# A change to a kernel

A Trainium2 kernel in raw Bass. Each change is traced through the code before it is run; then its result is given, and at the end why.

## The inputs

From the reference program:

~~~python
D_MODEL = 1024
BATCH = 1
SEQ = 512
DEPTH = 1
CHUNK = 64
SB_BLOCK = 128
SB_HEADS = 8
SB_HEAD_DIM = 64
SB_WIDTH = SB_HEADS * SB_HEAD_DIM
RET_HEADS = 8
RET_QK_DIM = 64
RET_V_DIM = 128
RET_QK_WIDTH = RET_HEADS * RET_QK_DIM
RET_V_WIDTH = RET_HEADS * RET_V_DIM
IN_COLS = 3 * SB_WIDTH + 2 * RET_QK_WIDTH + 2 * RET_V_WIDTH
N_BRANCHES = 2
ROPE_BASE = 10000.0
N_GROUPS = 4
EXPERTS_PER_GROUP = 4
N_EXPERTS = N_GROUPS * EXPERTS_PER_GROUP
TOP_K_IN_GROUP = 2
D_FF_EXPERT = 512
EPS = 1e-6
HEAD_DIM = 64
MIX_WIDTH = D_MODEL
N_HEADS_A = (MIX_WIDTH // 2) // HEAD_DIM
N_HEADS_B = (MIX_WIDTH // 2) // HEAD_DIM
D_NOPE = HEAD_DIM
D_ROPE = HEAD_DIM // 2
KV_RANK = 2 * HEAD_DIM
V_DIM = HEAD_DIM
IDX_HEADS = 8
IDX_DIM = HEAD_DIM
TOPK_MAX = 256
Q_BLOCK = 128
DILATED_PATTERNS = ((128, 1), (512, 4), (2048, 16))
CROSS_HEADS = 4
CROSS_HEAD_DIM = D_MODEL // CROSS_HEADS
MEM_TOKENS = 256
D_FF = 4 * D_MODEL
ROPE_THETA = 10000.0
NORM_EPS = 1e-6
_drawn_inputs = setup_inputs
def setup_inputs(seed=0):
    out = dict(first_inputs(seed))
    for name, value in second_inputs(seed + 1).items():
        if name != "x":
            out[name + "_2"] = value
    return out
def setup_inputs(seed=0):
    import zlib
    import numpy as np
    out = dict(_drawn_inputs(seed))
    spreads = {}
    factors = {'b_gate': 3.686,
     'ret_norm_g': 3.066,
     'b_group_router': 3.861,
     'b_expert_router': 4.508,
     'norm_mix_g_2': 3.004,
     'kv_norm_g_2': 8.0,
     'norm_cross_g_2': 8.0,
     'norm_mem_g_2': 8.0,
     'norm_mlp_g_2': 9.664,
     'norm_final_g_2': 7.425}
    for name, (base, spread) in spreads.items():
        noise = np.random.default_rng([zlib.crc32(name.encode()), seed]).standard_normal(out[name].shape)
        drawn = base * np.exp(spread * noise) if base else spread * noise
        out[name] = __import__('jax').numpy.asarray(drawn.astype(out[name].dtype))
    for name, factor in factors.items():
        out[name] = (out[name] * factor).astype(out[name].dtype)
    return out
~~~

## The kernel

This version passes the check below. Parts that the changes do not touch are left out, as marked.

~~~python
import numpy as np
import concourse.bass as bass
from concourse import mybir
F32 = mybir.dt.float32
FR = mybir.dt.float32r
I32 = mybir.dt.int32
U32 = mybir.dt.uint32
ACT = mybir.ActivationFunctionType
ALU = mybir.AluOpType
AX = mybir.AxisListType
P = 128
D = 1024
S = 512
KT = D // P
TB = S // P
HEADS = 8
HD = 64
RV = 128
NG, NE = 4, 16
# ... lines 20 to 30 left out
MOE_RING = 12
MOE_AHEAD = 4
PAIRS = NE // 2
SEG = {512: 0, 384: 512, 128: 896, 256: 1024}
SPAN = 1280
COLS = {}
# ... lines 37 to 59 left out
def build(nc, d, stop=None):
# ... lines 61 to 63 left out
    def sem(name):
        global COUNT
        COUNT+=1
        return nc.alloc_semaphore(name)
# ... lines 68 to 79 left out
    before = at("before", 130, [P, P])
# ... lines 81 to 95 left out
    def load_chunk(sp, c, i=0):
# ... lines 97 to 101 left out
    def split_hi(act, c, tiles_before, i=0, ti=0):
# ... lines 103 to 107 left out
        act.activation(w_hi[c % RING][:, :], raw[c % RING][:, :], ACT.Copy).then_inc(hi_ready, 1)
# ... lines 109 to 125 left out
    def dense_sync(sp, name, after=None):
# ... lines 127 to 134 left out
    def dense_pool(pool, name, after=None, between=None):
# ... lines 136 to 212 left out
    n_squared, n_added, n_summed, n_rooted, n_inverted, n_scaled, n_high, n_low = (
        sem("norm_" + x) for x in ("squared", "added", "summed", "rooted", "inverted", "scaled", "high", "low"))
    norms = {"sums": 0, "all": 0, "split": 0}
    class Norm:
# ... lines 217 to 264 left out
        def act_split(self, act):
            if self.hi is not None:
                for kt in range(KT):
                    act.wait_ge(n_scaled, KT * self.a + kt + 1)
                    act.activation(self.hi[:, kt, :], self.y[kt % 3][:, :], ACT.Copy).then_inc(n_high, 1)
# ... lines 270 to 275 left out
        def add_square(self, dve, kt):
# ... lines 277 to 282 left out
            dve.tensor_tensor(self.sum[:, :], a[:, :], b[:, :], ALU.add).then_inc(n_added, 1)
        def vector_invert(self, dve):
            dve.wait_ge(n_rooted, self.u + 1)
            dve.reciprocal(self.rstd[:, :], self.rms[:, :]).then_inc(n_inverted, 1)
        def vector_split(self, dve, ready=None):
# ... lines 288 to 311 left out
    def link(dve, ins):
        steps["dve"] += 1
        ins.then_inc(dve_step, 1)
        dve.wait_ge(dve_step, steps["dve"])
    def add_residual(dve, name, norm=None):
        t0 = FIRST_TILE[name]
        dve.wait_ge(bank_free, t0 + 4)
        for t in range(KT):
            dve.wait_ge(tile_done, t0 + t + 1)
            dve.tensor_tensor(res[:, t, :], res[:, t, :], psum[:, (t0 + t) % 4, :], ALU.add).then_inc(bank_free, 1)
# ... lines 322 to 345 left out
    with nc.Block() as block:
# ... lines 347 to 372 left out
        def _(act):
# ... lines 374 to 378 left out
            dense_act(act, "sb_q", lambda e, i, j, bank: e.activation(
                sb_q[:, j, :], psum[:, bank, :], ACT.Copy, scale=HD ** -0.5).then_inc(bank_free, 1))
            dense_act(act, "sb_k", lambda e, i, j, bank: e.activation(
                sb_k[:, j, :], psum[:, bank, :], ACT.Copy).then_inc(bank_free, 1))
# ... lines 383 to 394 left out
    Z = [flat[:, 1536 * b:1536 * b + SPAN] for b in range(2)]
    z_done, log1p_steps, l_done, lm_done, c_done, w_done, wm_done, y_done, y_high, y_low = (
        sem("sb_" + n) for n in ("scores", "log1p_steps", "softplus", "masked", "logs", "weights",
# ... lines 398 to 401 left out
    with nc.Block() as block:
        @block.tensor
        def _(pe):
            pe.wait_ge(bank_free, FIRST_TILE["gate_sb"] + 4)
            def scores(h):
# ... lines 407 to 414 left out
            def logs(h):
                pe.wait_ge(lm_done, h + 1)
                for j in range(TB):
                    o, n = span(j)
                    mm = pe.matmul(Z[h % 2][:, o:o + n], neg_tri[:, :], za[h % 2][:, o:o + n],
                                   start=False, stop=True, skip_group_check=True)
                    for j2 in range(j + 1, TB):
                        o2, n2 = span(j2)
                        mm = pe.matmul(Z[h % 2][:, o + n - n2:o + n], neg_ones[:, :], za[h % 2][:, o2:o2 + n2],
# ... lines 424 to 435 left out
            scores(0)
            for h in range(HEADS):
                if h + 1 < HEADS:
                    scores(h + 1)
# ... lines 440 to 444 left out
        def _(dve):
            def softplus(h):
                dve.wait_ge(log1p_steps, 3 * h + 3)
                dve.scalar_tensor_tensor(out=za[h % 2][:, :], in0=Z[h % 2], scalar=0.0, in1=za[h % 2][:, :],
                                         op0=ALU.max, op1=ALU.add).then_inc(l_done, 1)
# ... lines 450 to 459 left out
        def _(act):
            def log1p(h):
# ... lines 462 to 464 left out
                act.activation(za[h % 2][:, :], Z[h % 2], ACT.Abs).then_inc(log1p_steps, 1)
                act.wait_ge(log1p_steps, 3 * h + 1)
                act.activation(za[h % 2][:, :], za[h % 2][:, :], ACT.Exp, scale=-1.0).then_inc(log1p_steps, 1)
                act.wait_ge(log1p_steps, 3 * h + 2)
                act.activation(za[h % 2][:, :], za[h % 2][:, :], ACT.Ln, bias=1.0).then_inc(log1p_steps, 1)
            def weights(h):
# ... lines 471 to 473 left out
                act.activation(zw[h % 2][:, :], Z[h % 2], ACT.Exp).then_inc(w_done, 1)
            def high(p):
                act.wait_ge(y_done, 2 * p + 2)
                act.activation(y_hi[:, p, :], psum[:, 6 + p % 2, :], ACT.Copy).then_inc(y_high, 1)
# ... lines 478 to 487 left out
        def _(pool):
            def mask(buf, done):
                for j in range(TB):
                    o, _ = span(j)
                    ins = pool.affine_select(out=buf[:, o:o + P], in_=buf[:, o:o + P], compare_op=ALU.is_gt, fill=0.0,
                                             base=0, pattern=[[1, P]], channel_multiplier=-1)
                ins.then_inc(done, 1)
# ... lines 495 to 508 left out
    class Rotary:
# ... lines 510 to 542 left out
        def pool(self, pool, name, q, narrow_out=None):
            t = self.t[(self.first[name] + q) % 2]
            pool.wait_ge(bank_free, FIRST_TILE[name] + 2 * q + 2 + 4)
            if narrow_out is not None:
                pool.tensor_tensor(narrow_out, t[0][:, :], t[1][:, :], ALU.add).then_inc(rotated, 2)
            else:
                pool.tensor_tensor(t[0][:, :], t[0][:, :], t[1][:, :], ALU.subtract).then_inc(rotated, 1)
                pool.tensor_tensor(t[2][:, :], t[2][:, :], t[3][:, :], ALU.add).then_inc(rotated, 1)
        def move(self, sp, name, out, q, heads=4):
# ... lines 552 to 567 left out
    def gate_scalar(act):
        dense_act(act, "gate_sb", lambda e, i, j, bank: e.activation(
            gate[:, bass.ds(4 * i + j, 1), :], psum[:, bank:bank + 1, :], ACT.Sigmoid,
            bias=cols[:, bass.ds(4 * i + j + COLS["bgate"], 1)]).then_inc(bank_free, 1))
        for name in ("sb_out", "ret_q", "ret_k"):
            dense_act(act, name)
        dense_act(act, "ret_v", lambda e, i, j, bank: e.activation(
            ret_v[:, j % 4, bass.ds(512 * i + 256 * (j // 4), 256)], psum[:, bank, 0:256], ACT.Copy)
# ... lines 576 to 590 left out
    prod = [at(f"ret_prod{b}", 176 + 5 * b, [P, SPAN]) for b in range(2)]
# ... lines 592 to 595 left out
    rs_done, rp_done, rv_done, rc_done, rsq_done, rm_done, rr_done, ri_done, ry_done = (
        sem("ret_" + n) for n in ("scores", "decayed", "values", "copied", "squared", "summed", "rooted", "inverted",
                                  "normed"))
# ... lines 599 to 605 left out
    def retention_tensor(pe):
        rot1.wait(pe, "ret_k", 1)
        pe.wait_ge(bank_free, FIRST_TILE["ret_g"] + 4)
        def scores(h):
# ... lines 610 to 612 left out
            for j in range(TB):
                o, n = span(j)
                mm = pe.matmul(Z[h % 2][:, o:o + n], ret_k[r:r + HD, h // 2, j * P:(j + 1) * P],
# ... lines 616 to 630 left out
        scores(0)
        for h in range(HEADS):
            if h + 1 < HEADS:
                scores(h + 1)
# ... lines 635 to 638 left out
    def retention_vector(dve):
        def decayed(h):
# ... lines 641 to 644 left out
            for j in range(TB):
                o, n = span(j)
                ins = dve.tensor_tensor(prod[h % 2][:, o:o + n], Z[h % 2][:, o:o + n], dec[h % 2][:, 0:n], ALU.mult)
            ins.then_inc(rp_done, 1)
        def norm(h):
            dve.wait_ge(rr_done, h + 1)
            dve.reciprocal(rq[2][h % 2][:, :], rq[1][h % 2][:, :]).then_inc(ri_done, 1)
# ... lines 652 to 660 left out
    def retention_scalar(act):
        for h in range(HEADS + 1):
            if h < HEADS:
                act.wait_ge(rv_done, h + 1)
                act.activation(ret_y[:, h, :], psum[:, 6 + h % 2, :], ACT.Copy).then_inc(rc_done, 1)
# ... lines 666 to 668 left out
            if h >= 1:
# ... lines 670 to 673 left out
                act.activation(rq[1][g % 2][:, :], psum[:, 6 + g % 2, :], ACT.Sqrt, scale=1.0 / RV, bias=col("eps"))\
# ... lines 675 to 684 left out
    norm_mem = Norm("norm_mem", mem, "mem", 184, n_tok=MEM, hi=m_high, lo=m_low, bank=7, rstd_kb=140, y_kb=141)
# ... lines 686 to 696 left out
    def mix_scalar(act):
        t0, c0 = FIRST_TILE["ret_g"], FIRST_CHUNK["ret_g"]
        norm_mem.act_sum(act, lambda e, kt: e.wait_ge(mem_landed, 16), root=False)
        def high(t):
            act.wait_ge(g_mul, t + 1)
            act.activation(y_hi[:, t, :], g_tmp[t % 4][:, :], ACT.Copy).then_inc(g_hi, 1)
# ... lines 703 to 713 left out
        dense_act(act, "gate_ret", lambda e, i, j, bank: e.activation(
            gate2[:, bass.ds(4 * i + j, 1), :], psum[:, bank:bank + 1, :], ACT.Sigmoid,
            bias=cols[:, bass.ds(4 * i + j + COLS["bgate"] + KT, 1)]).then_inc(bank_free, 1))
        norm_mem.act_root(act)
        t0, c0 = FIRST_TILE["ret_out"], FIRST_CHUNK["ret_out"]
        for t in range(KT):
            act.wait_ge(m_add, t + 1)
            act.activation(x_hi[:, t, :], mix[:, t, :], ACT.Copy).then_inc(m_hi, 1)
# ... lines 722 to 724 left out
    def mix_vector(dve):
# ... lines 726 to 744 left out
        for t in range(KT):
# ... lines 746 to 751 left out
            dve.tensor_tensor(mix[:, t, :], mix[:, t, :], m_tmp[t % 4][:, :], ALU.add).then_inc(m_add, 1)
# ... lines 753 to 813 left out
    b_router, ranks, dest = small("bias", [P, NR]), small("ranks", [P, 36]), small("dest", [P, 2, TB], I32)
# ... lines 815 to 827 left out
    empty = small("empty", [P, LISTS], I32)
    r_in, lg_done, tr_done, tr_read, hn_stored, gdif_done, gexp_done, edif_done, eexp_done, both_done, rank_done, \
        slot_done, slots_zero, slots_full, list_landed = (sem("route_" + n) for n in (
            "in", "logits", "transposed", "rows_read", "rows_stored", "gdif", "gexp", "edif", "eexp", "both", "ranks",
            "slots", "zero", "full", "landed"))
# ... lines 833 to 839 stand in the diff
        pool.tensor_copy(token_col[b][:, :], list_tokens[:, bass.ds(2 * n + b, 1)]).then_inc(col_done, 1)
        pool.wait_ge(col_done, 4 * n + b + 1)
        pool.sem_inc(wait_seen, 1)
        pool.indirect_dma_start(
# ... lines 844 to 853 left out
    with nc.Block() as block:
        @block.sync
        def _(sp):
            for t, n in ((w_router, "w_router"), (b_router, "b_router"), (ranks, "ranks"), (dest, "dest"), (empty, "empty")):
                sp.dma_start(t[tuple([slice(None)] * len(t.shape))], d[n]).then_inc(r_in, 16)
            sp.wait_ge(r_in, 80)
# ... lines 860 to 866 stand in the diff
            sp.wait_ge(bank_free, FIRST_TILE["v_mem"] + KT + 4)
            sp.dma_start(kc_rows, kc_out[:, :, :]).then_inc(kv_moved, 16)
            sp.dma_start(vc_rows, vc_out[:, :, :]).then_inc(kv_moved, 16)
        @block.tensor
# ... lines 871 to 904 left out
        def _(act):
            def rows(q):
                for half in range(2):
# ... lines 908 to 910 left out
                    act.activation(hn_tok[q % 2][:, half * 512:(half + 1) * 512], psum[:, 4 + half, :], ACT.Copy)\
# ... lines 912 to 916 left out
            dense_act(act, "k_mem", lambda e, i, j, bank: e.activation(
                kc_out[:, 4 * i + j, :], psum[:, bank, 0:MEM], ACT.Copy).then_inc(bank_free, 1), between=lambda: rows(0))
# ... lines 919 to 925 left out
            dense_act(act, "v_mem", lambda e, i, j, bank: e.activation(
                vc_out[:, j % 2, bass.ds(512 * i + 256 * (j // 2), 256)], psum[:, bank, 0:256], ACT.Copy)
# ... lines 928 to 930 left out
        def _(dve):
            def first_best(values, top, eq, order, otop, one, nth, n):
                link(dve, dve.tensor_reduce(top, values, AX.X, ALU.max))
                link(dve, dve.tensor_tensor(eq[:, :, :], values, wide(top, [P, TB, n], 2), ALU.is_equal))
                link(dve, dve.tensor_tensor(order[:, :, :], eq[:, :, :], wide(nth, [P, TB, n], 1), ALU.mult))
                link(dve, dve.tensor_reduce(otop[:, :], order[:, :, :], AX.X, ALU.max))
# ... lines 937 to 941 left out
            link(dve, dve.tensor_tensor(lg[:, :, :], psum[:, 6, 0:TB * NR].rearrange("p (q n) -> p q n", n=NR), wide(b_router[:, :], [P, TB, NR], 1), ALU.add))
# ... lines 943 to 945 left out
            link(dve, dve.tensor_scalar(gpen[:, :, :], goh[:, :, :], BIG, -BIG, ALU.mult, ALU.add))
# ... lines 947 to 950 left out
            for q in range(TB):
                ins = dve.tensor_tensor(ml4[:, q], ml4[:, q], wide(gpen[:, q, :], [P, NG, 4], 2), ALU.add)
            link(dve, ins)
            first_best(ml[:, :, :], best[:, 0, :], eeq, eord, etop, eoh[:, 0], ranks[:, NG:NG + NE], NE)
            link(dve, dve.scalar_tensor_tensor(out=ml[:, :, :], in0=eoh[:, 0], scalar=-2 * BIG, in1=ml[:, :, :],
                                               op0=ALU.mult, op1=ALU.add))
            first_best(ml[:, :, :], best[:, 1, :], eeq, eord, etop, eoh[:, 1], ranks[:, NG:NG + NE], NE)
            dve.tensor_tensor(edif[:, :], best[:, 1, :], best[:, 0, :], ALU.subtract).then_inc(edif_done, 1)
            dve.tensor_tensor(both[:, :, :], eoh[:, 0], eoh[:, 1], ALU.add).then_inc(both_done, 1)
            for k in range(2):
                ins = dve.tensor_tensor(pick[:, k], eoh[:, k], wide(ranks[:, NG + NE:NG + 2 * NE], [P, TB, NE], 1), ALU.mult)
            link(dve, ins)
            for k in range(2):
                ins = dve.tensor_reduce(eid[:, k, :], pick[:, k], AX.X, ALU.add)
            link(dve, ins)
            dve.wait_ge(rank_done, 1)
            for k in range(2):
                ins = dve.tensor_tensor(pick[:, k], psum[:, 6, 0:TB * NE].rearrange("p (q e) -> p q e", e=NE),
                                        eoh[:, k], ALU.mult)
            link(dve, ins)
            for k in range(2):
                ins = dve.tensor_reduce(rank[:, k, :], pick[:, k], AX.X, ALU.add)
            link(dve, ins)
            link(dve, dve.tensor_scalar(w1[:, :, :], rank[:, :, :], float(P), None, ALU.is_ge))
            for n in (2, 3):
                src, dst = (w1, window) if n == 2 else (window, w1)
                link(dve, dve.scalar_tensor_tensor(out=dst[:, :, :], in0=rank[:, :, :], scalar=float(n * P),
                                                   in1=src[:, :, :], op0=ALU.is_ge, op1=ALU.add))
            link(dve, dve.tensor_scalar(slot_f[:, :, :], rank[:, :, :], float(LISTS), None, ALU.mult))
            link(dve, dve.scalar_tensor_tensor(out=slot_f[:, :, :], in0=w1[:, :, :], scalar=float(NE - P * LISTS),
                                               in1=slot_f[:, :, :], op0=ALU.mult, op1=ALU.add))
            link(dve, dve.tensor_tensor(slot_f[:, :, :], slot_f[:, :, :], eid[:, :, :], ALU.add))
            dve.tensor_copy(slot_i[:, :, :], slot_f[:, :, :]).then_inc(slot_done, 1)
            link(dve, dve.tensor_reduce(cmax[:, :], psum[:, 7, 0:NE], AX.X, ALU.max))
            link(dve, dve.tensor_scalar(rounds[:, :], cmax[:, :], float(P + 1), 1.0, ALU.is_ge, ALU.add))
            for n in (2, 3):
                link(dve, dve.scalar_tensor_tensor(out=rounds[:, :], in0=cmax[:, :], scalar=float(n * P + 1),
                                                   in1=rounds[:, :], op0=ALU.is_ge, op1=ALU.add))
            link(dve, dve.tensor_copy(rounds_i[:, :], rounds[:, :]))
            dve.wait_ge(gexp_done, 1)
            link(dve, dve.tensor_reduce(gsum[:, :], gexp[:, :, :], AX.X, ALU.add))
            link(dve, dve.reciprocal(pg[:, :], gsum[:, :]))
            dve.wait_ge(eexp_done, 1)
            link(dve, dve.tensor_scalar(eden[:, :], eexp[:, :], 1.0, None, ALU.add))
            link(dve, dve.reciprocal(einv[:, :], eden[:, :]))
# ... lines 996 to 1030 left out
    def expert_loop(eng, body):
        n_rounds = rounds_of(eng)
        with eng.Fori(0, n_rounds) as r:
            with eng.Fori(0, PAIRS) as i:
                body(r * PAIRS + i, i, r)
        return n_rounds
    with nc.Block() as block:
        @block.sync
        def _(sp):
            sp.wait_ge(kv_moved, 32)
            sp.wait_ge(credits, 1)
            def body(n, i, r):
# ... lines 1043 to 1056 stand in the diff
            def body(n, i, r):
                for b in range(2):
                    pool.wait_ge(tr[1], 2 * n + b + 1)
                    pool.sem_inc(wait_seen, 1)
                    pool.tensor_copy(row_col[b][:, :], list_rows[:, bass.ds(2 * n + b, 1)]).then_inc(col_done, 1)
# ... lines 1062 to 1072 left out
            n_rounds = expert_loop(pool, body)
            for b in range(2):
                pool.wait_ge(xg_landed[b], n_rounds * (16 * PAIRS) + 16)
                pool.sem_inc(wait_seen, 1)
        @block.tensor
        def _(pe):
            pe.sem_inc(moe_used, MOE_RING)
# ... lines 1080 to 1088 left out
                    for k in range(4):
                        mm = pe.transpose(psum[:, 6 + half, k * P:(k + 1) * P],
                                          xg[b][:, (4 * half + k) * P:(4 * half + k + 1) * P], ident[:, :])
                    mm.then_inc(tr[half], 1)
# ... lines 1093 to 1100 stand in the diff
                        mm.then_inc(moe_used, 1)
                mm.then_inc(moe_used, 1)
            def hidden_t(n, b):
                pe.wait_ge(h_ready, 2 * n + b + 1)
                pe.wait_ge(ht_read, 2 * n + b + 1)
                for k in range(4):
                    mm = pe.transpose(psum[:, 6, k * P:(k + 1) * P], hid[b][:, k * P:(k + 1) * P], ident[:, :])
                mm.then_inc(ht_done, 1)
# ... lines 1109 to 1116 stand in the diff
                                   ring[8 + 2 * b + k // 2][:, (k % 2) * D + half * 512:(k % 2) * D + half * 512 + 512],
                                   start=(k == 0), stop=(k == 3))
                if half == 0:
                    mm.then_inc(yy_done, 1)
# ... lines 1121 to 1144 left out
        def _(act):
            def rows_t(n, b):
                act.wait_ge(tr[0], 2 * n + b + 1)
                act.activation(xt[b][:, 0:4, :].rearrange("p k n -> p (k n)"), psum[:, 6, :], ACT.Copy)\
                   .then_inc(tr_ev[0], 1)
            def body(n, i, r):
                for b in range(2):
                    act.wait_ge(moe_used, MOE_RING * (n + 1) + 4 * b + 4)
                    act.activation(hid[b][:, :], psum[:, 2 * b, :], ACT.Silu).then_inc(silu_done, 1)
                for b in range(2):
                    for half in range(2):
# ... lines 1156 to 1160 left out
                        else:
                            act.wait_ge(moe_used, MOE_RING * (n + 1) + 2 * b + 10)
                        act.activation(yo[b][:, half * 512:half * 512 + 512], psum[:, 4 + half, :], ACT.Copy)\
# ... lines 1164 to 1195 left out
    norm3 = Norm("norm3", res, g12, 154, hi=x_hi, lo=x_lo, y_kb=164, sums=False)
    norm3.rstd = r12
    with nc.Block() as block:
# ... lines 1199 to 1205 left out
        def _(dve):
            def add(n):
# ... lines 1208 to 1210 left out
                dve.tensor_tensor(r4, r4, psum[:, 1 + n % 4, :].rearrange("p (k n) -> p k n", n=P), ALU.add)\
# ... lines 1212 to 1214 left out
            for q in range(TB):
# ... lines 1216 to 1218 left out
                dve.scalar_tensor_tensor(out=ysum[:, q, :], in0=yrow[1][q][:, :], scalar=gates2[:, 1, q:q + 1],
                                         in1=ysum[:, q, :], op0=ALU.mult, op1=ALU.add).then_inc(ys2, 1)
                if q >= 1:
                    add(2 * q - 2)
                    add(2 * q - 1)
            add(6)
            add(7)
            dve.wait_ge(eroot, 1)
            link(dve, dve.reciprocal(r1[:, :], erms[:, :]))
# ... lines 1228 to 1231 left out
            link(dve, dve.reciprocal(r2[:, :], erms[:, :]))
# ... lines 1233 to 1243 left out
        def _(act):
# ... lines 1245 to 1254 left out
            act.activation(erms[:, :], psum[:, 5, :], ACT.Sqrt, scale=1.0 / D, bias=col("eps")).then_inc(eroot, 1)
            act.wait_ge(esum_done, 1)
            act.activation(erms[:, :], esum[:, :], ACT.Sqrt, scale=1.0 / D, bias=col("eps")).then_inc(eroot, 1)
# ... lines 1258 to 1286 left out
    bias = at("kept_bias", 178, [P, SPAN])
# ... lines 1288 to 1303 left out
    INDEX = [(qt, h, SEG[P * (qt + 1)], P * (qt + 1)) for qt in range(1, TB) for h in range(HEADS)]
    names = ("q_idx", "k_idx", "ckv_wi", "q_nope", "q_rope", "k_rope", "q_b", "k_b", "v_b")
    def project_sync(sp):
        sp.dma_start(w_uk[:, :, :], d["w_uk"]).then_inc(proj_in, 16)
        o = SEG[P]
        sp.dma_start(bias[:, o:o + P], d["causal"][:, o:o + P]).then_inc(proj_in, 16)
# ... lines 1310 to 1312 left out
    def project_gpsimd(pool):
# ... lines 1314 to 1316 left out
        for qt in range(1, TB):
            o = SEG[P * (qt + 1)] + P * qt
            pool.wait_ge(li_added, HEADS * qt)
            pool.affine_select(out=bias[:, o:o + P], in_=bias[:, o:o + P], compare_op=ALU.is_ge, fill=-BIG,
# ... lines 1321 to 1327 left out
    def project_scalar(act):
# ... lines 1329 to 1333 left out
        act.activation(c_kv[:, :], psum[:, t0 % 4, :], ACT.Copy)
        act.activation(kv_sq[:, :], psum[:, t0 % 4, :], ACT.Square).then_inc(bank_free, 1)
        act.wait_ge(tile_done, t0 + 2)
        act.activation(w_eff[:, :, :].rearrange("p q h -> p (q h)"), psum[:, (t0 + 1) % 4, 0:TB * HEADS], ACT.Copy,
                       scale=HEADS ** -0.5 * HD ** -0.5).then_inc(bank_free, 1)
        split_hi(act, FIRST_CHUNK["ckv_wi"] + 2, t0 + 2)
        act.wait_ge(kv_summed, 1)
        act.activation(kv_rms[:, :], psum[:, 4, :], ACT.Sqrt, scale=1.0 / P, bias=col("eps")).then_inc(kv_rooted, 1)
# ... lines 1342 to 1347 left out
        dense_act(act, "q_nope", lambda e, i, j, bank: e.activation(
            qn[:, j, :], psum[:, bank, :], ACT.Copy).then_inc(bank_free, 1))
        act.wait_ge(ct_done, 1)
        act.activation(c_tok[:, :, :].rearrange("p q c -> p (q c)"), psum[:, 7, :], ACT.Copy).then_inc(ct_read, 1)
        for h in range(HEADS):
            act.wait_ge(ql_done, h + 1)
            act.activation(q_lat[:, h, :], psum[:, 4 + h % 4, :], ACT.Copy).then_inc(ql_read, 1)
        for name in ("q_rope", "k_rope", "q_b", "k_b"):
            dense_act(act, name)
        dense_act(act, "v_b", lambda e, i, j, bank: e.activation(
            v_b[:, j % 4, 256 * (j // 4):256 * (j // 4) + 256], psum[:, bank, 0:256], ACT.Copy).then_inc(bank_free, 1))
    def project_vector(dve):
        norm3.vector_split(dve, ready=lambda: None)
        rot2.vector(dve, "q_idx", 2)
        for kt in range(KT):
# ... lines 1363 to 1366 left out
        dve.reciprocal(kv_rstd[:, :], kv_rms[:, :]).then_inc(kv_inverted, 1)
# ... lines 1368 to 1371 left out
        for u, (qt, h, o, n) in enumerate(INDEX):
            dve.wait_ge(li_relu, u + 1)
            if h == 0:
                dve.tensor_scalar(bias[:, o:o + n], relu[u % 2][:, 0:n], w_eff[:, qt, h:h + 1], None, ALU.mult)\
                   .then_inc(li_added, 1)
            else:
                dve.wait_ge(li_added, u)
                dve.scalar_tensor_tensor(out=bias[:, o:o + n], in0=relu[u % 2][:, 0:n],
                                         scalar=w_eff[:, qt, h:h + 1], in1=bias[:, o:o + n],
                                         op0=ALU.mult, op1=ALU.add).then_inc(li_added, 1)
        def keep_eight(qt):
            o, n = SEG[P * (qt + 1)], P * (qt + 1)
            link(dve, dve.max(top8[:, :], bias[:, o:o + n]))
            link(dve, dve.match_replace(bias[:, o:o + n], top8[:, :], bias[:, o:o + n], -3e38))
        rounds8 = [qt for qt in range(1, TB) for _ in range(TOPK // 8)]
# ... lines 1387 to 1390 left out
        for k, turn in enumerate(turns8):
            upto = len(rounds8) * (5, 8, 10, 12)[k] // 12
            for qt in rounds8[done:upto]:
                keep_eight(qt)
            done = upto
            turn()
        for qt in rounds8[done:]:
            keep_eight(qt)
        link(dve, dve.tensor_scalar(bias[:, 0:SEG[P]], bias[:, 0:SEG[P]], -2e38, -BIG, ALU.is_gt, ALU.mult))
        o = SEG[2 * P]
        link(dve, dve.tensor_scalar(bias[:, o:o + 2 * P], bias[:, o:o + 2 * P], -2e38, -BIG, ALU.is_gt, ALU.mult))
    def project_tensor(pe):
# ... lines 1403 to 1409 left out
        for kt in range(KT):
# ... lines 1411 to 1429 left out
        for u, (qt, h, o, n) in enumerate(INDEX):
# ... lines 1431 to 1433 left out
            mm = pe.matmul(psum[:, 4 + u % 4, 0:n], q_i[r:r + HD, h // 2, qt * P:(qt + 1) * P],
# ... lines 1435 to 1455 left out
    A_HEADS = 2 * HEADS
    score = [at(f"score{b}", 48 + 5 * b, [P, SPAN]) for b in range(2)]
    prob_t = [at(f"prob_t{b}", 58 + 5 * b, [P, SPAN]) for b in range(2)]
    dil_bias = at("dil_bias", 68, [P, SPAN])
    o_lat = [at(f"o_lat{b}", 73 + 2 * b, [P, S]) for b in range(2)]
# ... lines 1461 to 1468 stand in the diff
        sp.dma_start(w_uv[:, :, :], d["w_uv"]).then_inc(a_in, 16)
        sp.dma_start(dil_bias[:, :], d["dil_bias"]).then_inc(a_in, 16)
    def attend_tensor(pe):
        def scores(h):
            if h >= 2:
                pe.wait_ge(t_read, h - 1)
            for qt in reversed(range(TB)):
                n = P * (qt + 1)
                o = SEG[n]
                out, q = Z[h % 2][:, o:o + n], slice(qt * P, (qt + 1) * P)
# ... lines 1479 to 1481 left out
                else:
                    r, g = HD * (h % 2), h % HEADS // 2
                    parts = [(q_b[r:r + HD, g, q], k_b[r:r + HD, g, 0:n])]
                for k, (lhs, rhs) in enumerate(parts):
# ... lines 1486 to 1492 stand in the diff
                    src = SEG[P * (qt + 1)] + P * j
                    dst = o + P * (qt - j)
                    mm = pe.transpose(Z[h % 2][:, dst:dst + P], score[h % 2][:, src:src + P], ident[:, :])
            mm.then_inc(t_done, 1)
        def values(h):
            r = HD * (h % 2)
            pe.wait_ge(t_read, h + 1)
            if h < HEADS:
                if h >= 1:
                    pe.wait_ge(ol_read, h)
                out = psum[:, 6, :]
            else:
                out = psum[r:r + HD, 7, :]
                if h % 2 == 0:
                    pe.wait_ge(av_low, h // 2)
# ... lines 1508 to 1512 left out
            mm.then_inc(ol_done if h < HEADS else av_done, 1)
        def from_latents(h):
            r = HD * (h % 2)
            pe.wait_ge(ol_read, h + 1)
            if h == 0:
                pe.wait_ge(a_in, 32)
            if h % 2 == 0 and h >= 2:
                pe.wait_ge(av_low, h // 2)
            pe.matmul(psum[r:r + HD, 7, :], w_uv[:, h, :], o_lat[h % 2][:, :], start=True, stop=True)\
              .then_inc(av_done, 1)
# ... lines 1523 to 1525 left out
        scores(0)
        for h in range(A_HEADS + 1):
            if h + 1 < A_HEADS:
                scores(h + 1)
            if h < A_HEADS:
# ... lines 1531 to 1535 left out
    def attend_vector(dve):
        def low(p):
            dve.wait_ge(av_high, p + 1)
            dve.tensor_tensor(y_lo[:, p, :], psum[:, 7, :], y_hi[:, p, :].bitcast(F32), ALU.subtract)\
               .then_inc(av_low, 1)
        def softmax(h):
            b = h % 2
            scale = (HD + 32) ** -0.5 if h < HEADS else HD ** -0.5
            dve.wait_ge(s_done, h + 1)
            if h >= 2:
                dve.wait_ge(t_done, h - 1)
            if h == 0:
                dve.wait_ge(proj_in, 32)
            if h == HEADS:
                dve.wait_ge(a_in, 32)
            link(dve, dve.tensor_tensor(score[b][:, :], Z[b], (bias if h < HEADS else dil_bias)[:, :], ALU.add))
            for qt in range(TB):
                n = P * (qt + 1)
                ins = dve.tensor_reduce(smax[b][:, qt:qt + 1], score[b][:, SEG[n]:SEG[n] + n], AX.X, ALU.max)
            link(dve, ins)
            dve.tensor_scalar(snmax[b][:, :], smax[b][:, :], -scale, None, ALU.mult).then_inc(s_read, 1)
# ... lines 1557 to 1564 stand in the diff
            ins.then_inc(s_norm, 1)
        softmax(0)
        for h in range(A_HEADS):
            if h >= HEADS + 3 and h % 2 == 1:
                low(h // 2 - 1)
            normalise(h)
            if h + 1 < A_HEADS:
                softmax(h + 1)
            if 3 <= h < HEADS + 3 and h % 2 == 1:
                low(h // 2 - 1)
        low(A_HEADS // 2 - 1)
    def attend_scalar(act):
        def high(p):
            act.wait_ge(av_done, 2 * p + 2)
            act.activation(y_hi[:, p, :], psum[:, 7, :], ACT.Copy).then_inc(av_high, 1)
        def exp(h):
            b = h % 2
            scale = (HD + 32) ** -0.5 if h < HEADS else HD ** -0.5
            act.wait_ge(s_read, h + 1)
            for qt in range(TB):
                n = P * (qt + 1)
# ... lines 1586 to 1591 stand in the diff
                act.wait_ge(ol_done, min(h - 1, HEADS))
            if h - 2 >= HEADS:
                act.wait_ge(av_done, h - 1)
            act.activation(prob_t[h % 2][:, :], Z[h % 2], ACT.Copy).then_inc(t_read, 1)
        def copy_latents(h):
            act.wait_ge(ol_done, h + 1)
            if h >= 2:
                act.wait_ge(av_done, h - 1)
# ... lines 1600 to 1605 stand in the diff
            if 1 <= h <= HEADS:
                copy_latents(h - 1)
            if h + 1 < A_HEADS:
                exp(h + 1)
# ... lines 1610 to 1615 stand in the diff
            project_sync(sp)
            attend_sync(sp)
# ... lines 1618 to 1623 stand in the diff
            attend_scalar(act)
        @block.vector
        def _(dve):
            project_vector(dve)
# ... lines 1628 to 1634 left out
    norm_cross = Norm("norm_cross", res, "cross", 160, hi=x_hi, lo=x_lo, bank=4)
    norm_mlp = Norm("norm_mlp", res, "mlp", 160, hi=x_hi, lo=x_lo, bank=4)
# ... lines 1637 to 1643 left out
    cs_done, cs_max, cs_exp, cs_norm, ct_done2, ct_read2, cv_done, cv_high, cv_low = (
        sem("cross_" + n) for n in ("scores", "max", "exp", "normed", "probs_t", "probs_t_read", "values",
                                    "values_high", "values_low"))
    with nc.Block() as block:
# ... lines 1648 to 1659 left out
        def _(act):
            residual_act(act, "out2", norm_cross)
            norm_cross.act_split(act)
            dense_act(act, "q_cross", lambda e, i, j, bank: e.activation(
                qc[:, bass.ds(4 * i + j, 1), :], psum[:, bank:bank + 1, :], ACT.Copy).then_inc(bank_free, 1))
            def exp(h):
                act.wait_ge(cs_max, h + 1)
                for q in range(TB):
                    ins = act.activation(cs[h % 2][:, q, :], flat[:, 1024 * (h % 2) + 256 * q:1024 * (h % 2) + 256 * (q + 1)],
                                         ACT.Exp, bias=cnm[h % 2][:, q:q + 1], scale=CH_DIM ** -0.5,
                                         accum_out=csm[h % 2][:, q:q + 1])
                ins.then_inc(cs_exp, 1)
            def copy_t(h):
# ... lines 1673 to 1675 left out
                act.activation(ct[h % 2][:, :, :].rearrange("p m n -> p (m n)"), flat[:, 2048:3072], ACT.Copy)\
                   .then_inc(ct_read2, 1)
            def high(t):
                act.wait_ge(cv_done, t + 1)
                act.activation(y_hi[:, t, :], psum[:, 6 + t % 2, :], ACT.Copy).then_inc(cv_high, 1)
            exp(0)
            for h in range(CH_HEADS):
                if h + 1 < CH_HEADS:
                    exp(h + 1)
# ... lines 1685 to 1689 left out
        def _(dve):
            add_residual(dve, "out2", norm_cross)
            norm_cross.vector_split(dve)
            def top(h):
                b = h % 2
                dve.wait_ge(cs_done, h + 1)
                link(dve, dve.tensor_reduce(cmx[b][:, :], flat[:, 1024 * b:1024 * b + 1024]
                                            .rearrange("p (q n) -> p q n", n=MEM), AX.X, ALU.max))
                dve.tensor_scalar(cnm[b][:, :], cmx[b][:, :], -CH_DIM ** -0.5, None, ALU.mult).then_inc(cs_max, 1)
            def normalise(h):
                b = h % 2
                dve.wait_ge(cs_exp, h + 1)
                link(dve, dve.reciprocal(cin[b][:, :], csm[b][:, :]))
                dve.tensor_tensor(cs[b][:, :, :], cs[b][:, :, :], wide(cin[b][:, :], [P, TB, MEM], 2), ALU.mult)\
                   .then_inc(cs_norm, 1)
# ... lines 1705 to 1709 left out
            for h in range(CH_HEADS):
                if h + 1 < CH_HEADS:
                    top(h + 1)
                normalise(h)
# ... lines 1714 to 1720 left out
        def _(pe):
# ... lines 1722 to 1726 left out
            def scores(h):
# ... lines 1728 to 1754 left out
            scores(0)
            for h in range(CH_HEADS):
                if h + 1 < CH_HEADS:
                    scores(h + 1)
# ... lines 1759 to 1863 left out
def _layout(v):
# ... lines 1865 to 1898 left out
    gu = np.concatenate([ge, ue], axis=1).reshape(PAIRS, 8, P, CHUNK_COLS)
    w_moe = np.concatenate([gu, de.reshape(PAIRS, 4, P, CHUNK_COLS)], axis=1)
# ... lines 1901 to 1916 left out
    decay = np.exp(log_gamma[:, None, None] * dist) * seen * HD ** -0.5
# ... lines 1918 to 1920 left out
    dil_bias = np.zeros((P, SPAN))
    causal = np.zeros((P, SPAN))
    for q in range(TB):
        n = P * (q + 1)
        dil_bias[:, SEG[n]:SEG[n] + n] = dil[q * P:(q + 1) * P, :n]
        causal[:, SEG[n]:SEG[n] + n] = np.where(rel[q * P:(q + 1) * P, :n] >= 0, 0, -BIG)
    wuk, wuv = a["w_uk_2"][0], a["w_uv_2"][0]
    small = np.concatenate([a["w_group_router"][0], a["w_expert_router"][0]], axis=1)
    return {
        "x": np.ascontiguousarray(a["x"][0].T.reshape(KT, P, S).transpose(1, 0, 2)),
        "mem": np.ascontiguousarray(a["mem_2"][0].T.reshape(KT, P, MEM).transpose(1, 0, 2)),
        "w_dense": w_dense, "w_moe": np.ascontiguousarray(w_moe[:, MOE_AHEAD:]),
        "w_moe_ahead": np.roll(w_moe[:, :MOE_AHEAD], -1, axis=0), "cols": np.ascontiguousarray(params),
# ... lines 1934 to 1942 left out
        "decay": decay.astype(f32), "dil_bias": dil_bias.astype(f32), "causal": causal.astype(f32),
# ... lines 1944 to 1961 left out
~~~

## The check

Each version is built for the chip and then run in the instruction-level simulator with its race detector on. The run must end, and the outputs must be finite and agree with the reference within bounds. A version can fail by a data race, a semaphore race, a deadlock, NaN or inf, wrong values, a read of memory that it has not written, or a refusal by the build. The simulator fills memory that was never written with NaN and refuses most reads of bytes that still belong to an earlier tile. The race detector takes semaphore waits and drains, with what follows from them, as order. Queue order serves between TensorE's matmuls and transposes, except in the row-tile case below; on another engine it does not order a compute instruction's write after an earlier compute instruction's read, whatever the distance. It also counts as data races, when nothing orders them, two engines on one PSUM bank and 32-partition quadrant, reads included; two matmuls from different row tiles of one tiling mode into one bank and quadrant; and two Pool instructions in which different Q7 cores both read or both write the same 16 partitions, the cores being counted from each operand's start partition. A wait on an engine's compute instruction covers its earlier compute instructions. Most reads of SBUF or PSUM bytes last written under another tensor's name are refused, padding included.

## Change 1, to the kernel above

~~~diff
--- before.py
+++ after.py
@@ -833,7 +833,7 @@
     hn_half = [sem(f"route_rows_stored{b}") for b in range(2)]
     ring = [at(f"moe_w{s}", (48 + 8 * s) if s < 8 else (144 + 8 * (s - 8)), [P, CHUNK_COLS]) for s in range(MOE_RING)]
     xg = [at(f"moe_x{b}", 176 + 4 * b, [P, D]) for b in range(2)]
-    moe_landed = [sem(f"moe_landed{s}") for s in range(MOE_RING)]
+    moe_landed = [sem(f"moe_landed{s}") for s in range(MOE_RING // 2)]
     xg_landed = [sem(f"moe_x_landed{b}") for b in range(2)]
     col_done, wait_seen, tokens_ready = sem("moe_column"), sem("moe_wait_seen"), sem("route_tokens")
     def gather(pool, n, b):
@@ -860,7 +860,7 @@
             sp.dma_start(slots.rearrange("(p l) o -> p (l o)", p=P), empty[:, :]).then_inc(slots_zero, 16)
             dense_sync(sp, "k_mem")
             for s in range(MOE_AHEAD):
-                sp.dma_start(ring[s][:, :], d["w_moe_ahead"][PAIRS - 1, s]).then_inc(moe_landed[s], 16)
+                sp.dma_start(ring[s][:, :], d["w_moe_ahead"][PAIRS - 1, s]).then_inc(moe_landed[s // 2], 16)
             sp.wait_ge(slots_full, 16 * 2 * TB)
             sp.dma_start(list_rows[:, :], slots.rearrange("(p l) o -> p (l o)", p=P)).then_inc(list_landed, 16)
             dense_sync(sp, "v_mem")
@@ -1043,14 +1043,14 @@
                 for s in range(MOE_AHEAD, MOE_RING):
                     sp.wait_ge(moe_used, MOE_RING * n + s + 1)
                     sp.dma_start(ring[s][:, :], d["w_moe"][bass.ds(i, 1), s - MOE_AHEAD].rearrange("a p n -> p (a n)"))\
-                      .then_inc(moe_landed[s], 16)
+                      .then_inc(moe_landed[s // 2], 16)
                 for s in range(MOE_AHEAD):
                     sp.wait_ge(moe_used, MOE_RING * n + MOE_RING + s + 1)
                     sp.dma_start(ring[s][:, :], d["w_moe_ahead"][bass.ds(i, 1), s].rearrange("a p n -> p (a n)"))\
-                      .then_inc(moe_landed[s], 16)
+                      .then_inc(moe_landed[s // 2], 16)
             n_rounds = expert_loop(sp, body)
-            for s in range(MOE_AHEAD):
-                sp.wait_ge(moe_landed[s], n_rounds * (16 * PAIRS) + 16)
+            for s in range(MOE_AHEAD // 2):
+                sp.wait_ge(moe_landed[s], n_rounds * (32 * PAIRS) + 32)
                 sp.sem_inc(wait_seen, 1)
         @block.gpsimd
         def _(pool):
@@ -1093,8 +1093,8 @@
             def project(n, b, m):
                 for kt in range(KT):
                     s = 4 * b + 2 * m + kt // 4
-                    if kt % 4 == 0:
-                        pe.wait_ge(moe_landed[s], 16 * n + 16)
+                    if kt == 0:
+                        pe.wait_ge(moe_landed[s // 2], 32 * n + 32)
                     mm = pe.matmul(psum[:, 2 * b + m, :], xt[b][:, kt, :],
                                    ring[s][:, (kt % 4) * FF:(kt % 4 + 1) * FF], start=(kt == 0), stop=(kt == KT - 1))
                     if kt == 3:
@@ -1109,8 +1109,7 @@
             def down(n, b, half):
                 if half == 0:
                     pe.wait_ge(ht_read, 2 * n + b + 2)
-                    pe.wait_ge(moe_landed[8 + 2 * b], 16 * n + 16)
-                    pe.wait_ge(moe_landed[9 + 2 * b], 16 * n + 16)
+                    pe.wait_ge(moe_landed[4 + b], 32 * n + 32)
                 pe.wait_ge(yy_read, 4 * n + 2 * b + half + 1)
                 for k in range(4):
                     mm = pe.matmul(psum[:, 4 + half, :], hidt[b][:, k, :],
@@ -1461,8 +1460,9 @@
     smax, snmax, ssum, sinv = ([at(f"{n}{b}", 77 + (4 * i + b) / 32, [P, TB]) for b in range(2)]
                                for i, n in enumerate(("smax", "snmax", "ssum", "sinv")))
     w_uv = at("w_uv", 144, [P, HEADS, HD])
-    a_in, s_done, s_read, s_exp, s_norm, t_done, t_read, ol_done, ol_read, av_done, av_high, av_low = (
-        sem("att_" + n) for n in ("in", "scores", "scores_read", "exp", "normed", "probs_t", "probs_t_read", "latents",
+    a_in, s_done, s_read, s_exp, s_inv, s_norm, s_norm_act, s_norm_pool, t_done, t_read, ol_done, ol_read, av_done, av_high, av_low = (
+        sem("att_" + n) for n in ("in", "scores", "scores_read", "exp", "inverted", "normed", "normed_act",
+                                  "normed_pool", "probs_t", "probs_t_read", "latents",
                                   "latents_read", "values", "values_high", "values_low"))
     def attend_sync(sp):
         sp.wait_ge(tile_done, FIRST_TILE["out2"])
@@ -1486,7 +1486,8 @@
                     mm = pe.matmul(out, lhs, rhs, start=(k == 0 and qt != 0), stop=(k == len(parts) - 1), skip_group_check=True)
             mm.then_inc(s_done, 1)
         def transposes(h):
-            pe.wait_ge(s_norm, h + 1)
+            for ready in (s_norm, s_norm_act, s_norm_pool):
+                pe.wait_ge(ready, h + 1)
             for j in range(TB):
                 o, n = span(j)
                 for qt in range(j, TB):
@@ -1557,8 +1558,9 @@
         def normalise(h):
             b = h % 2
             dve.wait_ge(s_exp, h + 1)
-            link(dve, dve.reciprocal(sinv[b][:, :], ssum[b][:, :]))
-            for qt in range(TB):
+            dve.reciprocal(sinv[b][:, :], ssum[b][:, :]).then_inc(s_inv, 1)
+            dve.wait_ge(s_inv, h + 1)
+            for qt in range(2):
                 n = P * (qt + 1)
                 ins = dve.tensor_scalar(score[b][:, SEG[n]:SEG[n] + n], score[b][:, SEG[n]:SEG[n] + n],
                                         sinv[b][:, qt:qt + 1], None, ALU.mult)
@@ -1586,6 +1588,11 @@
                 ins = act.activation(score[b][:, SEG[n]:SEG[n] + n], score[b][:, SEG[n]:SEG[n] + n], ACT.Exp,
                                      bias=snmax[b][:, qt:qt + 1], scale=scale, accum_out=ssum[b][:, qt:qt + 1])
             ins.then_inc(s_exp, 1)
+        def normalise(h):
+            b, n, o = h % 2, S, SEG[S]
+            act.wait_ge(s_inv, h + 1)
+            act.activation(score[b][:, o:o + n], score[b][:, o:o + n], ACT.Copy, scale=sinv[b][:, 3:4])\
+               .then_inc(s_norm_act, 1)
         def copy_t(h):
             act.wait_ge(t_done, h + 1)
             if h >= 2:
@@ -1600,6 +1607,7 @@
             act.activation(o_lat[h % 2][:, :], psum[:, 6, :], ACT.Copy).then_inc(ol_read, 1)
         exp(0)
         for h in range(A_HEADS):
+            normalise(h)
             if h >= HEADS + 3 and h % 2 == 1:
                 high(h // 2 - 1)
             copy_t(h)
@@ -1610,6 +1618,12 @@
             if 3 <= h < HEADS + 3 and h % 2 == 1:
                 high(h // 2 - 1)
         high(A_HEADS // 2 - 1)
+    def attend_gpsimd(pool):
+        for h in range(A_HEADS):
+            b, n, o = h % 2, 3 * P, SEG[3 * P]
+            pool.wait_ge(s_inv, h + 1)
+            pool.tensor_scalar(score[b][:, o:o + n], score[b][:, o:o + n], sinv[b][:, 2:3], None, ALU.mult)\
+                .then_inc(s_norm_pool, 1)
     with nc.Block() as block:
         @block.sync
         def _(sp):
@@ -1618,6 +1632,7 @@
         @block.gpsimd
         def _(pool):
             project_gpsimd(pool)
+            attend_gpsimd(pool)
         @block.scalar
         def _(act):
             project_scalar(act)
~~~

### Trace

**Step 1. Hunks.**
- 833: `moe_landed` shrinks from 12 semaphores to 6.
- 860: the ahead loads of slots 0..3 increment `moe_landed[s // 2]`.
- 1043: the loop loads of slots 4..11 and 0..3 increment the pair's semaphore. The final wait covers two pairs at `n_rounds * (32 * PAIRS) + 32`.
- 1093: `project` waits once, at kt 0, for `32 * n + 32`.
- 1109: `down` waits on `moe_landed[4 + b]`.
- 1461: adds `s_inv`, `s_norm_act` and `s_norm_pool`.
- 1486: `transposes` waits on three semaphores.
- 1557: DVE `normalise` publishes `s_inv` and scales only qt 0 and 1.
- 1586/1600: ACT gains `normalise(h)` (qt 3), called first in the loop body.
- 1610/1618: Pool gains `attend_gpsimd` (qt 2).

**Step 2. Pair indices and counts.** Slots (0,1)→0, (2,3)→1, (4,5)→2, (6,7)→3, (8,9)→4, (10,11)→5. In `project`, s at kt 0 is 4b+2m, so the index is 2b+m, and kt 4..7 uses s+1 in the same pair. `down` uses slots 8+2b and 9+2b, index 4+b. Pair 0 has 32 from the ahead loads, and n=0 waits for 32. Pair 2 gets its first 32 inside the body at n=0. For a middle trip, n=5 waits for 192, which is six loads of each of two slots for every pair. After one round of 8, pairs 0 and 1 stand at 32+256=288, and the final wait is 256+32. Counts agree.

**Step 3. Can a later load fill the count of a shared semaphore?** The Trainium skill's DMA page warns about two in-flight DMAs sharing one semaphore. The load of slot 0 for n+1 waits for `moe_used >= 12n + 13`, which with the initial 12 means slot 0 was used in trip n. That use follows the PE wait for 32n+32. So at the time of the wait only 32n+32 can have been issued, and the full value needs both DMAs. The same holds for slots 4..11 through `MOE_RING * n + s + 1`. For slots 8..11 the increments lie partly in unseen lines, but ACT's `MOE_RING * (n + 1) + 2 * b + 10` fits uses counted in half 1, after the wait. No semaphore race here.

**Step 4. Does the earlier wait for slot s+1 hang PE?** The load of slot 1 for n+1 needs slot 1 used in trip n, not slot 0 of n+1. The load of slot 5 in trip n needs 12n+6, met by trip n-1. SP issues in slot order, and none of its waits needs the pair's current use. It closes with `sp.wait_ge(moe_used, MOE_RING * n + s + 1)`.

**Step 5. Regions of the three scalers.** qt 3 is columns 0..511 (ACT), qt 2 is 512..895 (Pool), qt 0 is 896..1023 and qt 1 is 1024..1279 (DVE). They are disjoint and together cover 1280. The `sinv` columns are 3, 2 and 0..1. All operands are in SBUF, so Pool touches no PSUM. A [P,1] scale is allowed for an ACTIVATE. Whether the builder has a special rule for Copy is not shown.

**Step 6. Order of writes and reads.** `exp(h)` writes `score[b]` and `ssum[b]`, then increments `s_exp`. DVE waits for it, takes the reciprocal and increments `s_inv`. ACT and Pool wait for `s_inv >= h+1`, so exp's writes and `sinv` are ordered before them. The next write of `score[b]` is DVE `softmax(h+2)`, which waits for `t_done >= h+1`. `transposes(h)` waited for all three normalised counts, so ACT's and Pool's accesses precede that write. The reciprocal of h+2 comes after that softmax on DVE, so the reuse of `sinv[b]` is ordered as well. `exp(h+2)` waits for `s_read >= h+3`, after DVE had waited on its own reciprocal. No data race.

**Step 7. Does Pool's queue start late or block?** `attend_gpsimd` follows `project_gpsimd`, whose last visible work serves the index bias (`li_added`), which DVE finishes in `project_vector`. Some of its lines are unseen, but nothing printed there depends on attention. Pool then waits only for `s_inv`.

**Step 8. Early heads, ACT against DVE.** DVE runs softmax(0), normalise(0), softmax(1), normalise(1), and so on. ACT runs exp(0), normalise(0), copy_t(0), exp(1), and so on. At h=0, ACT waits for `s_inv >= 1`, which DVE gives after `s_exp` 1. DVE `softmax(1)` then waits for `s_done >= 2`, independent of ACT's copy. At h=3, DVE ends with low(0), waiting for `av_high >= 1`. ACT passes normalise(3), copy_t(3), exp(4), then high(0), and none of these needs anything after DVE's low(0): `s_inv` 4 and `s_read` 5 are already given. h=5, 7 and 9 run alike with p=1, 2 and 3.

**Step 9. Heads from HEADS+3 = 11.** Here the position changes. DVE at h=11:
`if h >= HEADS + 3 and h % 2 == 1: low(h // 2 - 1)` and then `normalise(h)`.
So it runs low(4), which begins with `dve.wait_ge(av_high, p + 1)`, i.e. `av_high >= 5`. ACT at h=11 now runs `normalise(h)` first, with `act.wait_ge(s_inv, h + 1)`, i.e. `s_inv >= 12`, and only afterwards high(4).

Is `av_high` already 5? high(0) to high(3) ran at h=3, 5, 7 and 9, and the branch `3 <= h < HEADS + 3` excludes 11, so it stands at 4. Is `s_inv` already 12? It rises once per DVE `normalise`, and heads 0..10 give 11. The twelfth comes from DVE normalise(11), behind low(4). The only printed increment of `av_high` is in `high`. ACT waits for DVE and DVE waits for ACT, on every schedule.

**Step 10. The rest of that state.** PE cannot help: it may finish values(9) and raise `av_done` to what high(4) needs, but ACT's queue does not reach high(4). Pool waits for `s_inv` 12 too. PE soon waits for the three normalised counts of head 11. In the old order ACT reached high(4) without waiting on DVE's normalise(11), so the cycle is new.

**Step 11. Weighing.** The pairing of the MoE semaphores holds in count and order, and the split normalisation is free of races in the printed lines. The ACT/DVE cycle at h=11 is certain, and no earlier fault was found. The remaining small doubt is a builder refusal of the scaled Copy. The forecast is a hang in the attention block: DVE at `av_high >= 5`, ACT at `s_inv >= 12`.

Verdict before the run: it deadlocks (chance of passing: 2 in 100).

### Result

The version deadlocked.

~~~text
DeadlockException: Deadlock detected!
simulate(): machine quiescent with 16 timeline(s) still parked — deadlock:
  core 0 I-5659: parked on SemWait { wait: SyncWait { sync_type: semaphore, id: 229, ant_name: Some("att_inverted"), wait_mode: sem_ge_imm, wait_value: Some(12), wait_reg: None }, receive_overhead_ns: 35 }
  core 0 I-6009: parked on SemWait { wait: SyncWait { sync_type: semaphore, id: 229, ant_name: Some("att_inverted"), wait_mode: sem_ge_imm, wait_value: Some(12), wait_reg: None }, receive_overhead_ns: 8 }
  core 0 I-6618: parked on SemWait { wait: SyncWait { sync_type: semaphore, id: 238, ant_name: Some("att_values_high"), wait_mode: sem_ge_imm, wait_value: Some(5), wait_reg: None }, receive_overhead_ns: 7 }
[cut]
~~~

## Trying a fix

Step 9 found this cycle: `att_inverted` parked at 12 is `s_inv` for ACT and Pool, and `att_values_high` parked at 5 is DVE's `low(4)`. The rest is cut. ACT must run `high` before `normalise(h)`, matching DVE's order; that also covers heads 13 and 15.

~~~diff
--- before.py
+++ after.py
@@ -1608,7 +1608,7 @@
         exp(0)
         for h in range(A_HEADS):
-            normalise(h)
             if h >= HEADS + 3 and h % 2 == 1:
                 high(h // 2 - 1)
+            normalise(h)
             copy_t(h)
             if 1 <= h <= HEADS:
~~~

`high(4)` now needs only `av_done >= 10`, whose producers belong to heads up to 9, so it can release DVE's `low(4)` and then `s_inv` reaches 12. Heads below 11 are unchanged, and no count or allocation moves. The remaining risk is a race or wrong value, in the MoE pairing or the split scaling, that the deadlock hid. The waits traced in steps 3 and 6 hold, so this risk is small. Chance of passing: 91 in 100.

The patched version passed the check.

The run confirms that with `high` first on ACT the cycle is gone and no hidden fault shows; the patched version was not run on a chip. The patch cures the fault and gives up nothing: DVE already held `s_inv` behind `low`. The forecast's release of `high(4)` rested on left-out lines of PE's loop. Calling DVE's `normalise(h)` before `low` would also break the cycle.

## Why change 1 failed

The deciding rule comes from the code: each queue runs in order, and each of the two increments stood behind its own engine's wait for the other increment. Before the change, DVE's `low` already stood before `normalise`, but ACT had no `s_inv` wait and reached `high(4)` without DVE's `normalise(11)`. A chip would hang too (not run); the hang page of the Trainium skill names unsatisfiable semaphore waits as a cause.

The trace in hindsight. The forecast was right. Step 9 decided it, and its two awaited values match the printed waits.

Step 4's last sentence is false: SP does not close with `sp.wait_ge(moe_used, MOE_RING * n + s + 1)`. That wait guards the loads of slots 4 to 11 at the head of its loop body; SP's last waits in that block are those on `moe_landed[s]` after the loop. The slip does not affect the forecast.

In step 10, "PE soon waits for the three normalised counts of head 11" rests on the left-out tail of PE's loop. `values(10)` also has a wait for `av_low` 5, and the message does not show where PE parked. Step 7 rested on left-out lines of `project_gpsimd`, and step 3 partly on left-out lines for slots 8 to 11.

The run got past the build, which settles step 11's doubt about the scaled Copy. The patched version keeps the paired `moe_landed` and the three-way scaling, so these passed the check with it.

To carry over. When a wait on another engine's result is added to a queue, check for every trip, above all where conditional calls change place, that the other engine issues that result before it waits, directly or through a third engine, for anything standing behind the new wait.
